# A change to a kernel

A Trainium2 kernel in Tile. Each change is traced through the code before it is run; then its result is given, and at the end why.

## The inputs

From the reference program:

~~~python
D_MODEL = 2048
BATCH = 1
SEQ = 512
DEPTH = 2
N_MIXERS = 2
NORM_EPS = 1e-6
ATT_HEADS = 16
ATT_HEAD_DIM = 128
ATT_WIDTH = ATT_HEADS * ATT_HEAD_DIM
IDX_HEADS = 16
IDX_HEAD_DIM = 64
TOPK_MAX = 256
Q_BLOCK = 128
A_IN = 4 * ATT_WIDTH + IDX_HEADS * IDX_HEAD_DIM + IDX_HEAD_DIM + IDX_HEADS
REL_BUCKETS = 32
REL_MAX_DIST = 128
SSM_EXPAND = 2
SSM_INNER = SSM_EXPAND * D_MODEL
SSM_HEAD_DIM = 64
SSM_HEADS = SSM_INNER // SSM_HEAD_DIM
SSM_GROUPS = 8
SSM_STATE = 128
SSM_CONV = 4
SSM_CHUNK = 128
SSM_CONV_CH = SSM_INNER + 2 * SSM_GROUPS * SSM_STATE
B_IN = SSM_INNER + SSM_CONV_CH + SSM_HEADS
N_A_LAYERS = (DEPTH + N_MIXERS - 1) // N_MIXERS
N_B_LAYERS = DEPTH // N_MIXERS
kernel_name = "hybrid_dsa_ssd_interleaved"
_drawn_inputs = setup_inputs
def setup_inputs(seed: int = 0) -> dict:
    key = jax.random.key(seed)
    ks = jax.random.split(key, 16)
    f32 = jnp.float32
    x = jax.random.normal(ks[0], (BATCH, SEQ, D_MODEL), f32)
    norm_w = 1.0 + 0.02 * jax.random.normal(ks[1], (DEPTH, D_MODEL), f32)
    a_w_in = jax.random.normal(ks[2], (N_A_LAYERS, D_MODEL, A_IN), f32) * D_MODEL ** -0.5
    a_w_out = jax.random.normal(ks[3], (N_A_LAYERS, ATT_WIDTH, D_MODEL), f32) * ATT_WIDTH ** -0.5
    rel_bias = 0.5 * jax.random.normal(ks[4], (REL_BUCKETS, ATT_HEADS), f32)
    b_w_in = jax.random.normal(ks[5], (N_B_LAYERS, D_MODEL, B_IN), f32) * D_MODEL ** -0.5
    b_conv_w = jax.random.normal(ks[6], (N_B_LAYERS, SSM_CONV, SSM_CONV_CH), f32) * SSM_CONV ** -0.5
    b_conv_b = 0.01 * jax.random.normal(ks[7], (N_B_LAYERS, SSM_CONV_CH), f32)
    dt0 = jnp.exp(jax.random.uniform(ks[8], (N_B_LAYERS, SSM_HEADS), f32,
                                     math.log(1e-3), math.log(1e-1)))
    b_dt_bias = dt0 + jnp.log(-jnp.expm1(-dt0))
    b_a_log = jnp.log(jax.random.uniform(ks[9], (N_B_LAYERS, SSM_HEADS), f32, 1.0, 16.0))
    b_d = 1.0 + 0.1 * jax.random.normal(ks[10], (N_B_LAYERS, SSM_HEADS), f32)
    b_norm_w = 1.0 + 0.02 * jax.random.normal(ks[11], (N_B_LAYERS, SSM_INNER), f32)
    b_w_out = jax.random.normal(ks[12], (N_B_LAYERS, SSM_INNER, D_MODEL), f32) * SSM_INNER ** -0.5
    final_norm_w = 1.0 + 0.02 * jax.random.normal(ks[13], (D_MODEL,), f32)
    return {"x": x, "norm_w": norm_w, "a_w_in": a_w_in, "a_w_out": a_w_out, "rel_bias": rel_bias,
            "b_w_in": b_w_in, "b_conv_w": b_conv_w, "b_conv_b": b_conv_b, "b_dt_bias": b_dt_bias,
            "b_a_log": b_a_log, "b_d": b_d, "b_norm_w": b_norm_w, "b_w_out": b_w_out,
            "final_norm_w": final_norm_w}
def setup_inputs(seed=0):
    import zlib
    import numpy as np
    out = dict(_drawn_inputs(seed))
    spreads = {}
    factors = {'b_conv_b': 5.589, 'b_norm_w': 4.043, 'final_norm_w': 2.774}
    for name, (base, spread) in spreads.items():
        noise = np.random.default_rng([zlib.crc32(name.encode()), seed]).standard_normal(out[name].shape)
        drawn = base * np.exp(spread * noise) if base else spread * noise
        out[name] = __import__('jax').numpy.asarray(drawn.astype(out[name].dtype))
    for name, factor in factors.items():
        out[name] = (out[name] * factor).astype(out[name].dtype)
    return out
~~~

## The kernel

This version passes the check below. Parts that the changes do not touch are left out, as marked.

~~~python
import math
from contextlib import ExitStack
import numpy as np
import concourse.bass as bass
import concourse.tile as tile
from concourse import mybir
from concourse._compat import with_exitstack
F32 = mybir.dt.float32
F32R = mybir.dt.float32r
AF = mybir.ActivationFunctionType
ALU = mybir.AluOpType
AX = mybir.AxisListType.X
P = 128
S = 512
D = 2048
KD = D // P
NB = S // P
HA = 16
HI = 64
TOPK = 128
EPS = 1e-6
INNER = 4096
KI = INNER // P
HB = 64
G = 8
STATE = 128
LEAD = 3
HOP = 2
WARM = 10
NEG = -1e30
FILL = -1e37
GONE = -3e38
C_NW0, C_NW1, C_FW, C_BNW, C_CW, C_CB, C_D = 0, 16, 32, 48, 80, 272, 320
NCOLS = 352
@with_exitstack
def kernel_body(
# ... lines 37 to 45 left out
    wbo: bass.AP,
    cols_in: bass.AP,
    heads_in: bass.AP,
    rel_in: bass.AP,
    onehot_in: bass.AP,
    outT: bass.AP,
):
    nc = tc.nc
    ve, sc, te, gp, sy = nc.vector, nc.scalar, nc.tensor, nc.gpsimd, nc.sync
    const = ctx.enter_context(tc.tile_pool(name="const", bufs=1))
    raw_pool = ctx.enter_context(tc.tile_pool(name="raw", bufs=3))
    slots = ctx.enter_context(tc.tile_pool(name="slots", bufs=86))
    small = ctx.enter_context(tc.tile_pool(name="small", bufs=24))
    banks = ctx.enter_context(tc.tile_pool(name="banks", bufs=4, space=bass.MemoryType.PSUM))
    dram = ctx.enter_context(tc.tile_pool(name="dram", bufs=1, space=bass.MemoryType.DRAM))
    ctx.enter_context(tc.manual_schedule())
    def T(name, dt=F32):
        return slots.tile([P, S], dt, tag="u", name=name)
    def SM(name, n=4):
        return small.tile([P, 4], F32, tag="sm", name=name)[:, :n]
    def PS(name):
        return banks.tile([P, S], F32, tag="s", name=name)
    def PS2(name):
        return late_banks[0].tile([P, 2, S], F32, tag="y", name=name)
    early_banks = [ExitStack()]
    early_banks.append(early_banks[0].enter_context(
        tc.tile_pool(name="banks_a", bufs=4, space=bass.MemoryType.PSUM)))
    late_banks = []
    def PSA(name):
        return early_banks[1].tile([P, S], F32, tag="a", name=name)
    def change_banks():
        early_banks[0].close()
        late_banks.append(ctx.enter_context(tc.tile_pool(name="banks_b", bufs=2, space=bass.MemoryType.PSUM)))
    def f(ap):
        return ap.bitcast(F32)
    def mul(out, a, b):
        ve.tensor_tensor(out=out, in0=a, in1=b, op=ALU.mult)
    def add(out, a, b):
        ve.tensor_tensor(out=out, in0=a, in1=b, op=ALU.add)
    def sub(out, a, b):
        ve.tensor_tensor(out=out, in0=a, in1=b, op=ALU.subtract)
    def split(hi, lo, src):
        sc.copy(out=hi, in_=src)
        yield HOP
        sub(lo, src, f(hi))
    def split_scaled(name, src, col):
        hi, lo = T(name + "h", F32R), T(name + "l", F32R)
        sc.activation(out=hi, in_=src, func=AF.Copy, scale=col)
        yield HOP
        ve.scalar_tensor_tensor(out=lo, in0=src, scalar=col, in1=f(hi), op0=ALU.mult, op1=ALU.subtract)
        return hi, lo
    ones = const.tile([P, P], F32, name="ones")
    ve.memset(ones, 1.0)
    warm = PS("warm")
    for _ in range(WARM):
        te.matmul(warm[:, :P], ones, ones, start=True, stop=True)
    def keep_warm(n):
        w = PS("warm")
        for _ in range(n):
            te.matmul(w[:, :P], ones, ones, start=True, stop=True)
    cols = const.tile([P, NCOLS], F32, name="cols")
    heads = const.tile([HB, 2], F32, name="heads")
    nw0 = const.tile([P, KD], F32, name="nw0")
    sy.dma_start(out=nw0, in_=cols_in[:, C_NW0:C_NW1])
    def cols_load():
        sy.dma_start(out=cols, in_=cols_in)
    def scale_cols():
        ve.tensor_scalar(out=cols[:, C_CW:C_D], in0=cols[:, C_CW:C_D], scalar1=0.5, scalar2=None, op0=ALU.mult)
    def col(base, k):
        if base == C_NW0:
            return nw0[:, k : k + 1]
        return cols[:, base + k : base + k + 1]
    ident = const.tile([P, P], F32, name="ident")
    tri = const.tile([P, P], F32, name="tri")
    cmax = const.tile([P, P], F32, name="cmax")
    m0 = const.tile([P, P], F32, name="m0")
    ve.memset(cmax, 3e38)
    ve.memset(m0, 0.0)
    gp.affine_select(out=ident, in_=ones, pattern=[[1, P]], compare_op=ALU.is_equal, fill=0.0,
                     base=0, channel_multiplier=-1)
    gp.affine_select(out=tri, in_=ones, pattern=[[1, P]], compare_op=ALU.is_ge, fill=0.0,
                     base=0, channel_multiplier=-1)
    gp.affine_select(out=cmax, in_=cmax, pattern=[[-1, P]], compare_op=ALU.is_ge, fill=FILL,
                     base=0, channel_multiplier=1)
    gp.affine_select(out=m0, in_=m0, pattern=[[-1, P]], compare_op=ALU.is_ge, fill=NEG,
                     base=0, channel_multiplier=1)
    rbc = const.tile([P, S], F32, name="rbc")
    rcol = const.tile([P, 4], F32, name="rcol")
    sc.copy(out=rcol, in_=ones[:, :4])
    qscale = const.tile([P, 4], F32, name="qscale")
    iwc = const.tile([P, NB, HA], F32, name="iwc")
    dt_tok = const.tile([P, NB, HB], F32, name="dt_tok")
    aloc = const.tile([P, NB, HB], F32, name="aloc")
    dtd = const.tile([P, 2, HB], F32, name="dtd")
    negA = const.tile([HB, 1], F32, name="negA")
    threads = []
    now = [0]
    def spawn(gen, delay=1):
        threads.append([now[0] + delay, gen])
    def run(gen):
        if gen is not None:
            spawn(gen, 0)
            step_threads()
    def step_threads():
        for th in list(threads):
            while th[0] <= now[0]:
                try:
                    th[0] = now[0] + max(next(th[1]) or 1, 1)
                except StopIteration:
                    threads.remove(th)
                    break
    class Dense:
        def __init__(self, src, ncol, nk, operand, evac, t0=0, t1=S, packed=False, early=None,
                     order=None, keep=(), given=None, bank=None):
            self.bank = bank
            self.order = list(order or range(nk // 4))
            self.keep, self.given = keep, given
            self.src, self.ncol, self.nk, self.operand, self.evac = src, ncol, nk, operand, evac
            self.t0, self.t1, self.packed, self.early = t0, t1, packed, early
            self.raw = {}
            self.w = {}
        def load(self, c, eng=sy):
            r = raw_pool.tile([P, 16 * P], F32, tag="raw", name="raw")
            src = self.src if self.nk == 16 else self.src[c]
            eng.dma_start(out=r[:, : 16 * self.ncol], in_=src.rearrange("p k j -> p (k j)"))
            n = 4 * self.ncol
            for u in range(4):
                self.raw[4 * c + u] = r[:, u * n : (u + 1) * n]
        def split_hi(self, u):
            n = 4 * self.ncol
            if self.given and u in self.given.keep:
                return
            if self.packed:
                w = T("wp", F32R).rearrange("p (k j) -> p k j", k=4)
                self.w[u] = [w[:, :, : self.ncol], w[:, :, self.ncol : 2 * self.ncol], w[:, :, : 2 * self.ncol]]
            else:
                self.w[u] = [T(nm, F32R)[:, :n].rearrange("p (k j) -> p k j", k=4) for nm in ("wh", "wl")]
            sc.copy(out=self.w[u][0], in_=self.raw[u].rearrange("p (k j) -> p k j", k=4))
        def split_lo(self, u):
            if self.given and u in self.given.keep:
                return
            hi, lo = self.w[u][:2]
            sub(lo, self.raw.pop(u).rearrange("p (k j) -> p k j", k=4), f(hi))
        def mm(self, u, kk):
            first = u == self.order[0] and kk == 0
            if first:
                self.acc = self.bank() if self.bank else PS("acc")
            ts, m = slice(self.t0, self.t1), self.ncol
            out = self.acc[:, : self.t1 - self.t0]
            held = self.given.w if self.given and u in self.given.keep else self.w
            w = [a[:, kk] for a in held[u]]
            k = 4 * u + kk
            xh, xl = self.operand(k)
            last = u == self.order[-1] and kk == 3
            if self.packed:
                te.matmul(out[: 2 * m], w[2], xh[:, ts], start=first, stop=last, skip_group_check=True)
                te.matmul(out[:m], w[0], xl[:, ts], start=False, stop=last, skip_group_check=True)
            else:
                te.matmul(out[:m], w[0], xh[:, ts], start=first, stop=False)
                te.matmul(out[:m], w[0], xl[:, ts], start=False, stop=False)
                te.matmul(out[:m], w[1], xh[:, ts], start=False, stop=last)
            if kk == 3 and u not in self.keep:
                del held[u]
            if last:
                run(self.evac(out if self.packed else out[:m]))
    class TokenMajor:
        given, early = None, None
        def __init__(self, src, operand, evac):
            self.src, self.operand, self.evac, self.nk = src, operand, evac, 64
            self.raw, self.w = {}, {}
        def load(self, c, eng=sy):
            r = raw_pool.tile([P, 16 * P], F32, tag="raw", name="raw")
            eng.dma_start(out=r, in_=self.src[c].rearrange("p k j -> p (k j)"))
            for u in range(4):
                self.raw[4 * c + u] = r[:, u * S : (u + 1) * S]
        def split_hi(self, u):
            self.w[u] = [T("wh", F32R), T("wl", F32R)]
            sc.copy(out=self.w[u][0], in_=self.raw[u])
        def split_lo(self, u):
            sub(self.w[u][1], self.raw.pop(u), f(self.w[u][0]))
        def mm(self, u, b):
            if u == 0 and b == 0:
                self.acc = [PSA("vacc") for _ in range(NB)]
            wh, wl = self.w[u]
            xh, xl = self.operand(u)
            bs, out = slice(b * P, (b + 1) * P), self.acc[b]
            te.matmul(out, xh[:, bs], wh, start=u == 0, stop=False)
            te.matmul(out, xh[:, bs], wl, start=False, stop=False)
            te.matmul(out, xl[:, bs], wh, start=False, stop=u == 15)
            if b == NB - 1:
                del self.w[u]
            if u == 15:
                run(self.evac(out, b))
    class FourTiles:
        given, early, nk = None, True, 64
        def __init__(self, src, evacs, t0):
            self.src, self.evacs, self.t0 = src, evacs, t0
            self.raw, self.w = {}, {}
        def load(self, k):
            load_x(k)
            if k < 4:
                self.raw[k] = T("rawu").rearrange("p (t j) -> p t j", t=4)
                sy.dma_start(out=self.raw[k], in_=self.src[:4, :, k].rearrange("t p j -> p t j"))
            elif k % 4 == 0:
                r = raw_pool.tile([P, 16 * P], F32, tag="raw", name="raw").rearrange("p (t k j) -> p t k j", t=4, k=4)
                sy.dma_start(out=r, in_=self.src[:4, :, k : k + 4].rearrange("t p k j -> p t k j"))
                for i in range(4):
                    self.raw[k + i] = r[:, :, i]
        def split_hi(self, k):
            self.x = prep_x(k)
            next(self.x)
            self.w[k] = [T("wh", F32R), T("wl", F32R)]
            sc.copy(out=self.cut(self.w[k][0]), in_=self.raw[k])
        def split_lo(self, k):
            for _ in self.x:
                pass
            hi, lo = self.w[k]
            sub(self.cut(lo), self.raw.pop(k), f(self.cut(hi)))
        def cut(self, w):
            return w.rearrange("p (t j) -> p t j", t=4)
        def mm(self, k, t):
            if k == 0 and t == 0:
                self.acc = [PSA("acc4")[:, : S - self.t0] for _ in range(4)]
            wh, wl = [a[:, t * P : (t + 1) * P] for a in self.w[k]]
            xh, xl = [a[:, self.t0 :] for a in xhl[k]]
            te.matmul(self.acc[t], wh, xh, start=k == 0, stop=False)
            te.matmul(self.acc[t], wh, xl, start=False, stop=False)
            te.matmul(self.acc[t], wl, xh, start=False, stop=k == KD - 1)
            if t == 3:
                del self.w[k]
            if k == KD - 1:
                run(self.evacs[t](self.acc[t]))
    tiles = []
    units = []
    hooks = {}
    def dense(src, ncol, nk, operand, evac, **kw):
        d = Dense(src, ncol, nk, operand, evac, **kw)
        tiles.append(d)
        if d.early is None:
            for u in d.order:
                units.append((d, u))
        return d
    def at_unit(idx, fn):
        hooks.setdefault(idx, []).append(fn)
    def rms_chain(acc, count, want_cols, done):
        ss = PS("ss")
        for b in range(NB):
            te.matmul(ss[:, b : b + 1], acc[:, b * P : (b + 1) * P], ones[:, 0:1], start=True, stop=True)
        r = yield from rsqrt_cols(ss[:, :4], count)
        yield 4
        bc = PS("bc")
        for b in range(NB):
            te.matmul(bc[:, b * P : (b + 1) * P], r[:, b : b + 1].to_broadcast([P, P]), ident,
                      start=True, stop=True)
        ve.tensor_copy(out=rbc, in_=bc)
        if want_cols:
            ve.tensor_copy(out=rcol, in_=r)
        if done:
            done()
    def rsqrt_cols(ss, count):
        n = ss.shape[1]
        v, r, t = SM("v", n), SM("r", n), SM("t", n)
        ve.tensor_scalar(out=v, in0=ss, scalar1=1.0 / count, scalar2=EPS, op0=ALU.mult, op1=ALU.add)
        sc.activation(out=t, in_=v, func=AF.Sqrt)
        yield HOP
        ve.reciprocal(out=r, in_=t)
        mul(t, r, r)
        ve.scalar_tensor_tensor(out=t, in0=t, scalar=-0.5, in1=v, op0=ALU.mult, op1=ALU.mult)
        ve.scalar_tensor_tensor(out=r, in0=t, scalar=1.5, in1=r, op0=ALU.add, op1=ALU.mult)
        return r
    class SquareSum:
        def __init__(self):
            self.acc = None
        def push(self, x):
            q = T("sq")
            sc.activation(out=q, in_=x, func=AF.Square)
            yield HOP
            if self.acc is None:
                self.acc = q
            else:
                add(self.acc, self.acc, q)
    xf, xhl = {}, {}
    def load_x(k):
        xf[k] = T("x")
        sy.dma_start(out=xf[k], in_=xT[k])
    def prep_x(k):
        xhl[k] = yield from split_scaled("x", xf[k], col(C_NW0, k))
    opA = lambda k: xhl[k]
    sum0 = SquareSum()
    def square_x():
        for k in range(KD):
            yield from sum0.push(xf.pop(k))
            yield 1
        yield 4
        yield from rms_chain(sum0.acc, D, True, after_rms0)
    def after_rms0():
        ve.tensor_scalar(out=qscale, in0=rcol, scalar1=P ** -0.5, scalar2=None, op0=ALU.mult)
    bias_scr = dram.tile([HA, P * 385], F32, name="bias_scr")
    def bias_setup():
        rel, oh = T("rel"), T("oh")
        sy.dma_start(out=rel[:32, :HA], in_=rel_in)
        sy.dma_start(out=oh[:32, :384], in_=onehot_in)
        yield 16
        r = PS("r")
        te.matmul(r[:HA, :384], rel[:32, :HA], oh[:32, :384], start=True, stop=True)
        rs, c0 = T("rs"), SM("c0", 1)
        ve.tensor_copy(out=c0[:HA], in_=r[:HA, 0:1])
        ve.tensor_scalar(out=rs[:HA, :384], in0=r[:HA, :384], scalar1=c0[:HA], scalar2=None, op0=ALU.subtract)
        dst = bias_scr.rearrange("h (p m) -> h p m", m=385)[:, :, 0:384]
        for g in range(4):
            sy.dma_start(out=dst[:, 32 * g : 32 * g + 32], in_=rs[:HA, None, :384].to_broadcast([HA, 32, 384]))
            yield 24
    def bias_load(h):
        b = T("bias")
        src = bias_scr[h : h + 1, 127 : 127 + P * 384]
        src = src.rearrange("o (p m) -> (o p) m", m=384)[:, 0:256]
        sy.dma_start(out=b[:, :256], in_=src)
        return b[:, :256]
    iqhl = {}
    ikhl = []
    score = {}
    sel = {}
    def evac_iq(t):
        def go(ps):
            a, b = T("iqa", F32R), T("iqb", F32R)
            for q, h, l in ((a, slice(0, HI), slice(HI, P)), (b, slice(HI, P), slice(0, HI))):
                sc.copy(out=q[h, :384], in_=ps[h])
                yield HOP
                sub(q[l, :384], ps[h], f(q[h, :384]))
            iqhl[t] = (a, b)
        return go
    def evac_idx(ps):
        ik, iw = T("ik"), T("iw")
        mul(ik[:HI], ps[:HI], rbc[:HI])
        mul(iw[HI : HI + HA], ps[HI : HI + HA], rbc[HI : HI + HA])
        hi, la, lb = T("ikh", F32R), T("ikla", F32R), T("iklb", F32R)
        ve.memset(f(la[HI:]), 0.0)
        ve.memset(f(lb[:HI]), 0.0)
        yield 1
        yield from split(hi[:HI], la[:HI], ik[:HI])
        sy.dma_start(out=f(hi[HI:]), in_=f(hi[:HI]))
        sy.dma_start(out=f(lb[HI:]), in_=f(la[:HI]))
        ikhl.extend([hi, la, lb])
        spawn(index_thread(iw), 14)
    def index_thread(iw):
        pt = PS("iwt")
        for b in range(NB):
            te.transpose(pt[:, b * HA : (b + 1) * HA], iw[HI : HI + HA, b * P : (b + 1) * P],
                         ident[HI : HI + HA, HI : HI + HA])
        ve.tensor_tensor(out=iwc, in0=pt[:, : NB * HA].rearrange("p (b h) -> p b h", h=HA),
                         in1=rcol[:, :, None].to_broadcast([P, NB, HA]), op=ALU.mult)
        ve.tensor_scalar(out=iwc, in0=iwc, scalar1=(HA * HI) ** -0.5, scalar2=None, op0=ALU.mult)
        yield 1
        hi, *los = ikhl
        for i in range(1, NB):
            w = (i + 1) * P
            s = T("score")
            score[i] = s
            for h in range(HA):
                q = iqhl[h // 2][h % 2]
                qs = slice((i - 1) * P, i * P)
                ps = PS("dots") if h % 3 == 2 else PSA("dots")
                te.matmul(ps[:, :w], q[:, qs], hi[:, :w], start=True, stop=False)
                te.matmul(ps[:, :w], q[:, qs], los[h % 2][:, :w], start=False, stop=True)
                rl = T("relu")
                yield 1
                sc.activation(out=rl[:, :w], in_=ps[:, :w], func=AF.Relu)
                yield HOP
                if h == 0:
                    ve.tensor_scalar(out=s[:, :w], in0=rl[:, :w], scalar1=iwc[:, i, h : h + 1], scalar2=None,
                                     op0=ALU.mult)
                else:
                    ve.scalar_tensor_tensor(out=s[:, :w], in0=rl[:, :w], scalar=iwc[:, i, h : h + 1],
                                            in1=s[:, :w], op0=ALU.mult, op1=ALU.add)
            dg = s[:, i * P : w]
            ve.tensor_tensor(out=dg, in0=dg, in1=cmax, op=ALU.min)
            spawn(topk_thread(i, w))
        iqhl.clear()
        ikhl.clear()
    def topk_thread(i, w):
        s = score.pop(i)
        for r in range(TOPK // 8):
            m8 = small.tile([P, 8], F32, tag="m8", name="m8")
            ve.max(out=m8, in_=s[:, :w])
            ve.match_replace(out=s[:, :w], in_to_replace=m8, in_values=s[:, :w], imm_value=GONE)
            yield i + 1
        ve.tensor_scalar(out=s[:, :w], in0=s[:, :w], scalar1=-2e38, scalar2=NEG, op0=ALU.is_gt, op1=ALU.mult)
        sel[i] = s
    silu_g, o_wait, og, oghl = {}, {}, {}, {}
    qhl, khl, vhl, bias_t = {}, {}, {}, {}
    def silu_from(ps, out):
        zr, t = T("zr"), T("th")
        ve.scalar_tensor_tensor(out=zr, in0=ps, scalar=0.5, in1=rbc, op0=ALU.mult, op1=ALU.mult)
        yield 1
        sc.activation(out=t, in_=zr, func=AF.Tanh)
        yield HOP
        ve.scalar_tensor_tensor(out=out, in0=t, scalar=1.0, in1=zr, op0=ALU.add, op1=ALU.mult)
    def evac_g(h):
        def go(ps):
            s = T("silug")
            yield from silu_from(ps, s)
            if h in o_wait:
                o = o_wait.pop(h)
                mul(o, o, s)
                og[h] = o
            else:
                silu_g[h] = s
        return go
    def evac_q(h):
        def go(ps):
            hi, lo = T("qh", F32R), T("ql", F32R)
            bias_t[h] = bias_load(h)
            yield from split(hi, lo, ps)
            qhl[h] = (hi, lo)
        return go
    def evac_k(h):
        def go(ps):
            kf, hi, lo = T("kf"), T("kh", F32R), T("kl", F32R)
            mul(kf, ps, rbc)
            yield 1
            yield from split(hi, lo, kf)
            k0 = T("k0", F32R)[:, : 2 * P]
            yield 1
            yield from split(k0[:, :P], k0[:, P:], kf[:, :P])
            khl[h] = (hi, lo, k0)
            spawn(head_thread(h), 3)
        return go
    def evac_v(grp):
        def go(ps, b):
            hi, lo = T("vh", F32R), T("vl", F32R)
            vhl[grp, b] = (hi, lo)
            sc.activation(out=hi, in_=ps, func=AF.Copy, scale=rcol[:, b : b + 1])
            yield HOP
            ve.scalar_tensor_tensor(out=lo, in0=ps, scalar=rcol[:, b : b + 1], in1=f(hi), op0=ALU.mult,
                                    op1=ALU.subtract)
        return go
    def head_thread(h):
# ... lines 483 to 485 left out
        la, lb, lc = T("la"), T("lb"), T("lc")
        prob = {3: la, 0: lb[:, :P], 2: lb[:, P:], 1: lc[:, : 2 * P]}
        for grp in ((3,), (2,), (1, 0)):
            ps = PS("sps")
            for i in grp:
                w = (i + 1) * P
                o = ps[:, :w]
# ... lines 493 to 500 left out
            yield 2
            for i in grp:
                w = (i + 1) * P
                o = ps[:, :w] if i else ps[:, 256 : 256 + P]
                l = prob[i]
                nm, sm = SM("nm", 1), SM("sm", 1)
                ve.scalar_tensor_tensor(out=l[:, :w], in0=o, scalar=qscale[:, i : i + 1],
                                        in1=(sel[i][:, :w] if i else m0), op0=ALU.mult, op1=ALU.add)
                if i == 0:
                    ve.scalar_tensor_tensor(out=l[:, :P], in0=ps[:, 256 + P :], scalar=qscale[:, :1], in1=l[:, :P],
                                            op0=ALU.mult, op1=ALU.add)
                if i:
                    add(l[:, w - 2 * P : w], l[:, w - 2 * P : w], bias)
                else:
                    add(l[:, :P], l[:, :P], bias[:, P:])
                yield 1
                ve.tensor_reduce(out=nm, in_=l[:, :w], op=ALU.max, axis=AX, negate=True)
                yield 1
                sc.activation(out=l[:, :w], in_=l[:, :w], func=AF.Exp, bias=nm, accum_out=sm)
                yield HOP
                ve.reciprocal(out=sm, in_=sm)
                ve.tensor_scalar(out=l[:, :w], in0=l[:, :w], scalar1=sm, scalar2=None, op0=ALU.mult)
            yield 1
        yield 2
        pt = {}
        for grp in ((2, 3), (1,), (0,)):
            ps = PS("ptp")
            n = 0
            hi, lo = T("pth", F32R), T("ptl", F32R)
            for j in grp:
                for i in range(j, NB):
                    te.transpose(ps[:, n + (i - j) * P : n + (i - j + 1) * P],
                                 prob[i][:, j * P : (j + 1) * P], ident)
                w = (NB - j) * P
                pt[j] = (hi[:, n : n + w], lo[:, n : n + w])
                n += w
            yield 2
            if 3 in grp:
                pt[3] = hi[:, 2 * P :]
                sc.copy(out=hi[:, :n], in_=ps[:, :n])
                yield HOP
                sub(lo[:, : 2 * P], ps[:, : 2 * P], f(hi[:, : 2 * P]))
                sub(hi[:, n:], ps[:, 2 * P : n], f(hi[:, 2 * P : n]))
            else:
                yield from split(hi[:, :n], lo[:, :n], ps[:, :n])
            yield 1
        yield 3
        o, o3 = PS("av"), PS("av3")
        for j in range(NB):
            hs = slice((h % 4) * P, (h % 4 + 1) * P)
            vh, vl = vhl[h // 4, j]
            if j == NB - 1:
                te.matmul(o3[:, : 2 * P], vh[:, hs], pt[j], start=True, stop=False)
                te.matmul(o3[:, :P], vl[:, hs], pt[j][:, :P], start=False, stop=True)
                if h % 4 == 3:
                    del vhl[h // 4, j]
                break
            ph, pl = pt[j]
            te.matmul(o[:, j * P :], vh[:, hs], ph, start=j == 0, stop=False, skip_group_check=True)
            te.matmul(o[:, j * P :], vh[:, hs], pl, start=False, stop=False, skip_group_check=True)
            te.matmul(o[:, j * P :], vl[:, hs], ph, start=False, stop=j == NB - 2, skip_group_check=True)
            if h % 4 == 3:
                del vhl[h // 4, j]
        res = T("og")
        yield 2
        t3 = T("t3")[:, : 2 * P]
        sc.copy(out=t3, in_=o3[:, : 2 * P])
        yield HOP
        add(t3[:, :P], t3[:, :P], t3[:, P:])
        add(o[:, 3 * P :], o[:, 3 * P :], t3[:, :P])
        if h in silu_g:
            mul(res, o, silu_g.pop(h))
            og[h] = res
        else:
            sc.copy(out=res, in_=o)
            o_wait[h] = res
    def og_convert_thread():
        for h in range(HA):
            while h not in og:
                yield 1
            x = og.pop(h)
            hi, lo = T("ogh", F32R), T("ogl", F32R)
            yield from split(hi, lo, x)
            oghl[h] = (hi, lo)
        sel.clear()
    x1_scr = dram.tile([KD, P, S], F32, name="x1_scr")
    xres, x1hl = {}, {}
    sum1 = SquareSum()
    def res_load(src, j):
        xres[j] = T("xres")
        sy.dma_start(out=xres[j], in_=src[j])
    def evac_oa(j):
        def go(ps):
            x1 = xres.pop(j)
            add(x1, x1, ps)
            sy.dma_start(out=x1_scr[j], in_=x1)
            if j + 2 < KD:
                res_load(xT, j + 2)
            if j < KD - 1:
                yield 1
            x1hl[j] = yield from split_scaled("x1", x1, col(C_NW1, j))
            yield from sum1.push(x1)
            if j == KD - 1:
                oghl.clear()
                spawn(rms_chain(sum1.acc, D, False, None), 8)
        return go
    r_scr = dram.tile([HB, 768], F32, name="r_scr")
    dt_ready = [False]
    def evac_dt(ps):
        H = slice(0, HB)
        v, v2 = T("dtv")[H], T("dtl")[H]
        sc.copy(out=v2, in_=ps[HB:])
        yield HOP
        add(v, v2, ps[H])
        mul(v, v, rbc[H])
        yield 2
        ve.tensor_scalar(out=v, in0=v, scalar1=heads[:, 0:1], scalar2=None, op0=ALU.add)
        a, u, z, w, pz = T("a")[H], T("uu")[H], T("z")[H], T("w")[H], T("pz")[H]
        yield 1
        sc.activation(out=a, in_=v, func=AF.Abs)
        yield 1
        sc.activation(out=u, in_=a, func=AF.Exp, scale=-1.0)
        yield HOP
        ve.tensor_scalar(out=z, in0=u, scalar1=2.0, scalar2=None, op0=ALU.add)
        for c in range(2 * NB):
            yield 2
            ve.reciprocal(out=w[:, c * 64 : (c + 1) * 64], in_=z[:, c * 64 : (c + 1) * 64])
# ... lines 628 to 631 left out
        ve.tensor_scalar(out=pz, in0=w, scalar1=1.0 / 15, scalar2=1.0 / 13, op0=ALU.mult, op1=ALU.add)
# ... lines 633 to 637 left out
        ve.tensor_scalar(out=v, in0=v, scalar1=0.0, scalar2=None, op0=ALU.max)
        yield 3
        dt = T("dt")[H]
        ve.scalar_tensor_tensor(out=dt, in0=pz, scalar=2.0, in1=v, op0=ALU.mult, op1=ALU.add)
        sc.activation(out=negA, in_=heads[:, 1:2], func=AF.Exp)
        yield HOP
        ve.tensor_scalar(out=negA, in0=negA, scalar1=-1.0, scalar2=None, op0=ALU.mult)
        ad, one = a, u
        ve.tensor_scalar(out=ad, in0=dt, scalar1=negA, scalar2=None, op0=ALU.mult)
        ve.memset(one, 1.0)
        yield 3
        scans = []
        for c in range(NB):
            t = T("scan")[H]
            n = S - c * P
            ve.tensor_tensor_scan(out=t[:, :n], data0=one[:, :n], data1=ad[:, c * P :], initial=0.0,
                                  op0=ALU.mult, op1=ALU.add)
            scans.append(t)
            yield 2
        r0, r1, r2, r3 = scans
        for o, src in ((0, r0[:, : 2 * P]), (256, r2[:, : 2 * P]), (512, r1[:, :P]), (640, r3[:, :P])):
            sy.dma_start(out=r_scr[:, o : o + src.shape[1]], in_=src)
        yield 8
        pt = PS("dtp")
        for c in range(NB):
            te.transpose(pt[:, c * HB : (c + 1) * HB], dt[:, c * P : (c + 1) * P], ident[H, H])
            te.transpose(pt[:, 256 + c * HB : 256 + (c + 1) * HB], scans[c][:, :P], ident[H, H])
        yield 2
        ve.tensor_copy(out=dt_tok, in_=pt[:, :256].rearrange("p (c h) -> p c h", h=HB))
        ve.tensor_copy(out=aloc, in_=pt[:, 256:].rearrange("p (c h) -> p c h", h=HB))
        end = PS("end")
        for c, last in ((0, 2 * P - 1), (1, P - 1)):
            te.matmul(end[:, c * HB : (c + 1) * HB], scans[c][:, last : last + 1].to_broadcast([HB, P]), ident[H, H],
                      start=True, stop=True)
        yield 2
        ve.tensor_tensor(out=dtd, in0=end[:, : 2 * HB].rearrange("p (c h) -> p c h", h=HB), in1=aloc[:, :2],
                         op=ALU.subtract)
        yield 1
        sc.activation(out=dtd, in_=dtd, func=AF.Exp)
        yield HOP
        ve.tensor_tensor(out=dtd, in0=dtd, in1=dt_tok[:, :2], op=ALU.mult)
        dt_ready[0] = True
# ... lines 680 to 686 left out
        sc.activation(out=hh, in_=rw, func=AF.Identity, scale=col(C_CW, 4 * ct + 3), bias=col(C_CB, ct))
# ... lines 688 to 693 left out
        sc.activation(out=t, in_=hh, func=AF.Tanh)
        yield HOP
        ve.scalar_tensor_tensor(out=out, in0=t, scalar=1.0, in1=hh, op0=ALU.add, op1=ALU.mult)
# ... lines 697 to 733 left out
        ve.tensor_tensor(out=cut(cba)[:, 0:4:2], in0=cut(pa)[:, 0:4:2], in1=tri2, op=ALU.mult)
        sc.copy(out=cut(cba)[:, 1:4:2], in_=cut(pa)[:, 1:4:2])
        cbl = T("cbl")
        sc.copy(out=cut(cbl)[:, :2], in_=cut(pb)[:, 1:4:2])
        yield 2
        add(cut(cbl)[:, :2], cut(cbl)[:, :2], cut(pb)[:, 0:4:2])
        ve.tensor_tensor(out=cut(cbb)[:, :2], in0=cut(cbl)[:, :2], in1=tri2, op=ALU.mult)
        yield 2
        pt = PS("bt")
# ... lines 743 to 749 left out
    def evac_x(p):
        def go(ps):
            v = T("xs")
            yield from conv_silu(ps, p, v)
            xs[p] = v
        return go
    def evac_z(p):
        def go(ps):
            v = T("zs")
            yield from silu_from(ps, v)
            zs[p] = v
            yield from try_yg(p)
        return go
    yg_scr = dram.tile([KI, P, S], F32, name="yg_scr")
    sum2 = SquareSum()
    SPILL = 24
    def try_yg(p):
        if p in zs and p in yy:
            y = yy.pop(p)
            mul(y, y, zs.pop(p))
            if p < SPILL:
                sy.dma_start(out=yg_scr[p], in_=y)
                yg[p] = None
            else:
                yg[p] = y
            yield 1
            yield from sum2.push(y)
    def bc_load(p):
        ts = []
        for m in range(3):
            t = T("bc")
            src = r_scr[2 * p : 2 * p + 2, 256 * m : 256 * (m + 1)]
            sy.dma_start(out=t.rearrange("p (e l) -> p e l", e=2), in_=src[None].to_broadcast([P, 2, 256]))
            ts.append(t)
        bcl[p] = ts
    heads2 = lambda a: a.rearrange("p (c e d) -> p c e d", e=2, d=64)
    xst, sth = {}, {}
    def xst_make(p):
        xst[p] = PS("xst")
        for c in range(NB):
            te.transpose(xst[p][:, c * P : (c + 1) * P], xs[p][:, c * P : (c + 1) * P], ident)
# ... lines 791 to 795 left out
        ps = xst.pop(p)
# ... lines 797 to 799 left out
        ve.tensor_tensor(out=heads2(v), in0=heads2(ps), in1=dt_tok[:, :, hs, None].to_broadcast([P, NB, 2, 64]),
                         op=ALU.mult)
        ve.tensor_tensor(out=heads2(d2), in0=heads2(ps[:, :256]),
                         in1=dtd[:, :, hs, None].to_broadcast([P, 2, 2, 64]), op=ALU.mult)
# ... lines 804 to 818 left out
        hi, lo = T("xd2h", F32R), T("xd2l", F32R)
# ... lines 820 to 832 left out
    def yoff_make(p):
        sh, sl, ch, cl = sth.pop(p)
        yo = PS("yo")
        for e in range(2):
            o, es = yo[:, 256 * e : 256 * e + 256], slice(e * P, (e + 1) * P)
            te.matmul(o, sh[:, es], ch[:, 256:], start=True, stop=False)
            te.matmul(o, sh[:, es], cl[:, 256:], start=False, stop=False)
            te.matmul(o, sl[:, es], ch[:, 256:], start=False, stop=True)
        return yo
    BLOCK = (0, 2, None)
# ... lines 843 to 859 left out
        sc.activation(out=t, in_=t, func=AF.Exp, scale=-1.0)
        yield HOP
        ve.tensor_tensor(out=t3, in0=t3, in1=cb[:, None, :].to_broadcast([P, 2, 256]), op=ALU.mult)
# ... lines 863 to 928 left out
    PACE = 11
# ... lines 930 to 958 left out
    def yg_reload(p):
        if yg[p] is None:
            ygr[p] = T("ygr")
            sy.dma_start(out=ygr[p], in_=yg_scr[p])
        else:
            ygr[p] = yg[p]
    def yg_convert(p):
        yghl[p] = yield from split_scaled("yg", ygr.pop(p), col(C_BNW, p))
    x2 = {}
    sum3 = SquareSum()
    def residual_ob(t, ps, j, ts):
        mul(t, ps, rbc[:, ts])
        add(t, t, xres[j][:, ts])
    def evac_ob(j):
        def go(ps):
            t = half_of_two() if j >= KD - 5 else T("x2")
            residual_ob(t, ps, j, slice(0, S))
            del xres[j]
            if j + 2 < KD:
                res_load(x1_scr, j + 2)
            yield 1
            yield from sum3.push(t)
            sc.activation(out=t, in_=t, func=AF.Copy, scale=col(C_FW, j))
            x2[j] = t
        return go
    def evac_last(half):
        def go(ps):
            j = KD - 1
            ts = slice(256 * half, 256 * half + 256)
            if half == 0:
# ... lines 989 to 993 left out
            sc.activation(out=t, in_=t, func=AF.Copy, scale=col(C_FW, j))
            yield HOP if half else 6
            ss = PS("ss")
            for sq, base in ((sum3.acc, ts.start), (q, 0)):
                if half and sq is q:
                    keep_warm(4)
                for b in range(2):
                    te.matmul(ss[:, b : b + 1], sq[:, base + b * P : base + (b + 1) * P], ones[:, 0:1],
                              start=sq is sum3.acc and b == 0, stop=sq is q, skip_group_check=True)
            if half:
                keep_warm(4)
            r = yield from rsqrt_cols(ss[:, :2], D)
            yield 1 if half else 6
            bc = PS("bc")
            for b in range(2):
                te.matmul(bc[:, b * P : (b + 1) * P], r[:, b : b + 1].to_broadcast([P, P]), ident,
                          start=True, stop=True)
            rf = T("rf")[:, :256]
            if not half:
                sc.copy(out=rf, in_=bc[:, :256])
                yield 1
            for j in range(0, KD, 2):
                o = T("out")
                for e in range(2):
                    mul(o[:, 256 * e : 256 * e + 256], x2[j + e][:, ts],
                        bc[:, :256] if half and j + e < KD - 5 else rf)
                if half and j == 0:
                    sc.copy(out=rf, in_=bc[:, :256])
                sy.dma_start(out=outT[j : j + 2, :, ts].rearrange("j p l -> p j l"),
                             in_=o.rearrange("p (j l) -> p j l", j=2))
                yield 1 if half else 2
        return go
    def mark():
        return len(units)
    both = []
    def half_of_two():
        if not both:
            a = PS2("acc2")
            both.extend([a[:, 0], a[:, 1]])
        return both.pop(0)
    first = FourTiles(wa, [evac_iq(t) for t in range(4)], P)
    for k in range(KD):
        units.append((first, k))
    for t in range(4, 8):
        dense(wa[t], P, 16, opA, evac_iq(t), t0=P)
    dense(wai, 80, 16, opA, evac_idx)
    for h in range(12):
        dense(wa[8 + h], P, 16, opA, evac_g(h))
    for h in range(HA):
        if h % 4 == 0:
            d = TokenMajor(wav[h // 4], opA, evac_v(h // 4))
            tiles.append(d)
            for u in range(16):
                units.append((d, u))
        bank = (lambda: PSA("acca")) if h % 4 in (1, 2) else None
        dense(wa[24 + 2 * h], P, 16, opA, evac_q(h), bank=bank)
        dense(wa[25 + 2 * h], P, 16, opA, evac_k(h), bank=bank)
    u_fill_a = mark()
    for h in range(12, HA):
        dense(wa[8 + h], P, 16, opA, evac_g(h))
    u_out_a = mark()
    for j in range(KD):
        dense(wao[j], P, 16, lambda k: oghl[k], evac_oa(j))
    u_b = mark()
# ... lines 1058 to 1071 left out
    u_out_b = mark()
    for j in range(KD - 1):
        dense(wbo[j], P, 32, opO, evac_ob(j))
    first_half = dense(wbo[KD - 1], P, 32, opO, evac_last(0), t1=256, keep=(4, 5, 6, 7))
    dense(wbo[KD - 1], P, 32, opO, evac_last(1), t0=256, order=range(7, -1, -1), given=first_half)
    u_end = mark()
    at_unit(36, lambda: spawn(bias_setup(), 0))
# ... lines 1079 to 1081 left out
    at_unit(u_b - 16, change_banks)
    at_unit(u_b - 4, lambda: sy.dma_start(out=heads, in_=heads_in))
    at_unit(u_b, lambda: spawn(ssd_thread(), 1))
    EARLY = 18
    def convert_thread():
# ... lines 1087 to 1090 left out
        for p in range(KI):
            while p >= EARLY and now[0] < 4 * (u_out_b - 3):
                yield 1
            while p not in yg:
                yield 1
            while nxt < KI and nxt in yg and nxt <= p + 3:
                yg_reload(nxt)
                nxt += 1
            spawn(yg_convert(p), 0)
            if p < EARLY:
                yield 4
            else:
                yield 1
    at_unit(u_out_b - 24, lambda: spawn(convert_thread(), 0))
    at_unit(u_out_b + 5, lambda: spawn(rms_chain(sum2.acc, INNER, False, x1hl.clear), 0))
    at_unit(u_out_b + 1, lambda: [res_load(x1_scr, j) for j in range(2)])
    chunks = [(d, c) for d in tiles if d.early is None for c in range(1 if d.given else d.nk // 16)]
    nxt_chunk = [0]
    def load_next(eng=sy):
        if nxt_chunk[0] < len(chunks):
            d, c = chunks[nxt_chunk[0]]
            d.load(c, eng)
            nxt_chunk[0] += 1
    def split_now(i):
        d, u = units[i]
        d.split_hi(u)
        d.split_lo(u)
    for k in range(KD):
        first.load(k)
        if k == 11:
            cols_load()
    for _ in range(3):
        load_next()
    for i in range(LEAD):
        split_now(i)
    at_unit(20, scale_cols)
    for i in range(u_end):
        j = i + LEAD
        for kk in range(4):
            now[0] = 4 * i + kk
            if j < u_end and kk == 0:
                units[j][0].split_hi(units[j][1])
            if j < u_end and kk == 2:
                units[j][0].split_lo(units[j][1])
                if units[j][1] % 4 == 3 and units[j][0].early is None and not units[j][0].given:
                    load_next()
            if kk == 0:
                for fn in hooks.get(i, []):
                    fn()
            step_threads()
            units[i][0].mm(units[i][1], kk)
    now[0] += 1
# ... lines 1143 to 1145 left out
def _rel_onehot():
    n = np.maximum(255 - np.arange(384), 0)
    nf = np.maximum(n, 1).astype(np.float32)
    large = 16 + (np.log(nf / np.float32(16)) / np.float32(math.log(8.0)) * np.float32(16)).astype(np.int32)
    bucket = np.where(n < 16, n, np.minimum(large, 31))
    return (bucket[None, :] == np.arange(32)[:, None]).astype(np.float32)
def _tiled(w):
    k, n = w.shape
    return np.ascontiguousarray(w.reshape(k // P, P, n // P, P).transpose(2, 1, 0, 3))
def _cols(v):
    return np.ascontiguousarray(v.reshape(-1, P).T)
def kernel(**inputs):
# ... lines 1158 to 1163 left out
    a = v["a_w_in"][0]
    w = HA * P
    qk = _np.stack([a[:, i * w : (i + 1) * w].reshape(D, HA, P) for i in range(2)], axis=2)
    main = _np.concatenate([a[:, 4 * w : 4 * w + 1024], a[:, 3 * w : 4 * w], qk.reshape(D, 2 * w)], axis=1)
    wv = a[:, 2 * w : 3 * w].reshape(4, 4, P, 4, S)
# ... lines 1169 to 1173 left out
    arrays = {
        "xT": _np.ascontiguousarray(v["x"][0].T).reshape(KD, P, S),
        "wa": _tiled(main),
        "wav": _np.ascontiguousarray(wv.transpose(3, 0, 2, 1, 4)),
        "wai": _np.ascontiguousarray(idx.reshape(KD, P, 80).transpose(1, 0, 2)),
        "wao": _tiled(v["a_w_out"][0]),
        "wb": _tiled(b[:, :nb]),
        "wbd": _np.ascontiguousarray(b[:, nb:].reshape(KD, P, HB).transpose(1, 0, 2)),
        "wbo": _np.ascontiguousarray(
            v["b_w_out"][0].reshape(2, KD, P, KD, P).transpose(3, 0, 2, 1, 4)),
        "cols": _np.ascontiguousarray(_np.concatenate(
            [_cols(v["norm_w"][0]), _cols(v["norm_w"][1]), _cols(v["final_norm_w"]), _cols(v["b_norm_w"][0]),
             conv_w, _cols(v["b_conv_b"][0]), _cols(dexp)], axis=1)),
        "heads": _np.ascontiguousarray(_np.stack([v["b_dt_bias"][0], v["b_a_log"][0]], axis=1)),
        "rel": _np.ascontiguousarray(v["rel_bias"]),
        "onehot": _rel_onehot(),
    }
    nc = _bacc.Bacc("TRN2", target_bir_lowering=False, num_devices=1)
    args = [nc.dram_tensor(n, x.shape, _mybir.dt.from_np(x.dtype), kind="ExternalInput").ap()
            for n, x in arrays.items()]
    args.append(nc.dram_tensor("out_0_dram", (KD, P, S), F32, kind="ExternalOutput").ap())
# ... lines 1195 to 1200 left out
~~~

## The check

Each version is built for the chip and then run in the instruction-level simulator with its race detector on. The run must end, and the outputs must be finite and agree with the reference within bounds. A version can fail by a data race, a semaphore race, a deadlock, NaN or inf, wrong values, a read of memory that it has not written, or a refusal by the build. The simulator fills memory that was never written with NaN and refuses most reads of bytes that still belong to an earlier tile. Tile gives a tile its slot at its first write; tiles of one tag take their slots in the order in which the code first writes them, while other ready work may be reordered; a deadlock over slots is found when the kernel is built.

## Change 1, to the kernel above

~~~diff
--- before.py
+++ after.py
@@ -106,7 +106,7 @@
     cols = const.tile([P, NCOLS], F32, name="cols")
     heads = const.tile([HB, 2], F32, name="heads")
     nw0 = const.tile([P, KD], F32, name="nw0")
-    sy.dma_start(out=nw0, in_=cols_in[:, C_NW0:C_NW1])
+    sc.dma_start(out=nw0, in_=cols_in[:, C_NW0:C_NW1])
     def cols_load():
         sy.dma_start(out=cols, in_=cols_in)
     def scale_cols():
@@ -131,7 +131,7 @@
                      base=0, channel_multiplier=1)
     rbc = const.tile([P, S], F32, name="rbc")
     rcol = const.tile([P, 4], F32, name="rcol")
-    sc.copy(out=rcol, in_=ones[:, :4])
+    ones_r = const.tile([P, P], F32R, name="ones_r")
     qscale = const.tile([P, 4], F32, name="qscale")
     iwc = const.tile([P, NB, HA], F32, name="iwc")
     dt_tok = const.tile([P, NB, HB], F32, name="dt_tok")
@@ -245,7 +245,7 @@
             load_x(k)
             if k < 4:
                 self.raw[k] = T("rawu").rearrange("p (t j) -> p t j", t=4)
-                sy.dma_start(out=self.raw[k], in_=self.src[:4, :, k].rearrange("t p j -> p t j"))
+                sc.dma_start(out=self.raw[k], in_=self.src[:4, :, k].rearrange("t p j -> p t j"))
             elif k % 4 == 0:
                 r = raw_pool.tile([P, 16 * P], F32, tag="raw", name="raw").rearrange("p (t k j) -> p t k j", t=4, k=4)
                 sy.dma_start(out=r, in_=self.src[:4, :, k : k + 4].rearrange("t p k j -> p t k j"))
@@ -292,11 +292,15 @@
         for b in range(NB):
             te.matmul(ss[:, b : b + 1], acc[:, b * P : (b + 1) * P], ones[:, 0:1], start=True, stop=True)
         r = yield from rsqrt_cols(ss[:, :4], count)
-        yield 4
+        dg, dh, dl = T("dg"), T("dgh", F32R), T("dgl", F32R)
+        ve.tensor_tensor(out=dg.rearrange("p (b j) -> p b j", j=P), in0=ident[:, None, :].to_broadcast([P, NB, P]),
+                         in1=r[:, :, None].to_broadcast([P, NB, P]), op=ALU.mult)
+        yield 1
+        yield from split(dh, dl, dg)
+        yield 1
         bc = PS("bc")
-        for b in range(NB):
-            te.matmul(bc[:, b * P : (b + 1) * P], r[:, b : b + 1].to_broadcast([P, P]), ident,
-                      start=True, stop=True)
+        te.matmul(bc, ones_r, dh, start=True, stop=False)
+        te.matmul(bc, ones_r, dl, start=False, stop=True)
         ve.tensor_copy(out=rbc, in_=bc)
         if want_cols:
             ve.tensor_copy(out=rcol, in_=r)
@@ -346,8 +350,13 @@
         sy.dma_start(out=rel[:32, :HA], in_=rel_in)
         sy.dma_start(out=oh[:32, :384], in_=onehot_in)
         yield 16
+        relh, rell, ohr = T("relh", F32R)[:32, :HA], T("rell", F32R)[:32, :HA], T("ohr", F32R)[:32, :384]
+        sc.copy(out=ohr, in_=oh[:32, :384])
+        yield from split(relh, rell, rel[:32, :HA])
+        yield 1
         r = PS("r")
-        te.matmul(r[:HA, :384], rel[:32, :HA], oh[:32, :384], start=True, stop=True)
+        te.matmul(r[:HA, :384], relh, ohr, start=True, stop=False)
+        te.matmul(r[:HA, :384], rell, ohr, start=False, stop=True)
         rs, c0 = T("rs"), SM("c0", 1)
         ve.tensor_copy(out=c0[:HA], in_=r[:HA, 0:1])
         ve.tensor_scalar(out=rs[:HA, :384], in0=r[:HA, :384], scalar1=c0[:HA], scalar2=None, op0=ALU.subtract)
@@ -523,27 +532,31 @@
             yield 1
         yield 2
         pt = {}
-        for grp in ((2, 3), (1,), (0,)):
-            ps = PS("ptp")
-            n = 0
-            hi, lo = T("pth", F32R), T("ptl", F32R)
-            for j in grp:
-                for i in range(j, NB):
-                    te.transpose(ps[:, n + (i - j) * P : n + (i - j + 1) * P],
-                                 prob[i][:, j * P : (j + 1) * P], ident)
-                w = (NB - j) * P
-                pt[j] = (hi[:, n : n + w], lo[:, n : n + w])
-                n += w
+        for run_of in (((2, 3), (1,)), ((0,),)):
+            done = []
+            for grp in run_of:
+                ps = PS("ptp")
+                n = 0
+                hi, lo = T("pth", F32R), T("ptl", F32R)
+                for j in grp:
+                    for i in range(j, NB):
+                        te.transpose(ps[:, n + (i - j) * P : n + (i - j + 1) * P],
+                                     prob[i][:, j * P : (j + 1) * P], ident)
+                    w = (NB - j) * P
+                    pt[j] = (hi[:, n : n + w], lo[:, n : n + w])
+                    n += w
+                done.append((grp, ps, n, hi, lo))
             yield 2
-            if 3 in grp:
-                pt[3] = hi[:, 2 * P :]
-                sc.copy(out=hi[:, :n], in_=ps[:, :n])
-                yield HOP
-                sub(lo[:, : 2 * P], ps[:, : 2 * P], f(hi[:, : 2 * P]))
-                sub(hi[:, n:], ps[:, 2 * P : n], f(hi[:, 2 * P : n]))
-            else:
-                yield from split(hi[:, :n], lo[:, :n], ps[:, :n])
-            yield 1
+            for grp, ps, n, hi, lo in done:
+                if 3 in grp:
+                    pt[3] = hi[:, 2 * P :]
+                    sc.copy(out=hi[:, :n], in_=ps[:, :n])
+                    yield HOP
+                    sub(lo[:, : 2 * P], ps[:, : 2 * P], f(hi[:, : 2 * P]))
+                    sub(hi[:, n:], ps[:, 2 * P : n], f(hi[:, 2 * P : n]))
+                else:
+                    yield from split(hi[:, :n], lo[:, :n], ps[:, :n])
+                yield 1
         yield 3
         o, o3 = PS("av"), PS("av3")
         for j in range(NB):
@@ -1115,7 +1128,10 @@
         d, u = units[i]
         d.split_hi(u)
         d.split_lo(u)
-    for k in range(KD):
+    first.load(0)
+    sc.copy(out=rcol, in_=ones[:, :4])
+    sc.copy(out=ones_r, in_=ones)
+    for k in range(1, KD):
         first.load(k)
         if k == 11:
             cols_load()
~~~

### Trace

1. The hunks in order.
 - `nw0` load moves from the `sy` queue to the `sc` queue.
 - The early `rcol` copy goes; `ones_r` [128,128] F32R joins `const`, 512 B per partition.
 - The four `rawu` loads move to the `sc` queue.
 - `rms_chain`: new slot tiles `dg`, `dh`, `dl` (tag "u"); `bc` now comes from two 512-wide F32R matmuls.
 - `bias_setup`: new `relh`, `rell`, `ohr` (tag "u"); one F32 matmul becomes two F32R ones.
 - `head_thread`: groups (2,3) and (1,) are transposed together into two "s" banks, then (0,).
 - Prologue: `first.load(0)`, the `rcol` and `ones_r` copies, then loads 1 to 15.

2. DMA queues. Is a DMA from ACT legal, and is its data waited for? The Trainium skill's DMA page lists SP and ACT as the two HWDGE issuers for plain copies. `rawu` tiles are still written by one DMA each and read by `sc.copy(out=self.cut(self.w[k][0]), in_=self.raw[k])` and the later `sub`. The framework tracks those tiles, so the waits use completion semaphores, not queue order. `nw0` is read through `col(C_NW0, k)` in `split_scaled`, equally tracked. Neither DMA waits for a reused slot, so ACT is not blocked by one at the start.

3. Prologue order. Loads run k=0, then 1..15; `k == 11` is still met and `cols_load()` is issued once. Raw tiles are still first written at k=4, 8, 12 and then by `load_next` three times, the same order as before. Does anything read `rcol` or `ones_r` before their copies? `rcol` readers are `after_rms0`, `index_thread` and `evac_v`, all after `rms_chain` writes it. `ones_r` is read only in `rms_chain`, which runs from the unit loop, after `sc.copy(out=ones_r, in_=ones)`. `ones` is memset much earlier. Closed by emission order plus tracking.

4. SBUF space. Slots 86*2048 = 176128; raw 3*8192 = 24576. Const before: five [P,P] tiles 2560, cols 1408, rbc 2048, iwc 256, dt_tok 1024, aloc 1024, dtd 512, nw0 64, and heads, rcol, qscale, negA at 32 each = 128, giving 9024. Small with 32 B rounding: 24*32 twice = 1536. Sum 211264, plus 512 gives 211776. Against about 212,800, about 1,000 B remain. The printed allocations fit; left-out lines print no further constants to add.

5. `rms_chain` values. `dg[p, b, j] = ident[p, j] * r[p, b]`, so block b is the diagonal of column b. `ones_r.T @ dg` gives element (m, b*128+j) = r[j, b]. Formerly `r[:, b].to_broadcast` as lhsT with `ident` as rhs gave the sum over p of r[p, b]*ident[p, j] = r[j, b]. Same result. For j=0, b=0: r[0,0]; b=3, j=127: r[127,3]. The hi part rounds, `dl` carries the remainder, and 1.0 is exact. The output is 512 fp32 columns, one bank; start on the first matmul, stop on the second.

6. `rms_chain` operands and timing. `dg` is F32 from DVE, two SBUF inputs both starting at partition 0. `dh` is written as F32R by ACT and `dl` as F32R by DVE, the same form as weight splits. Old delay before `bc` was 4; new is 1 + HOP 2 + 1 = 4. For the third call at `u_out_b + 5`, step 20: rsqrt 2 plus 4 puts `rbc` near step 26; the first `evac_ob` comes at step 31. No consumer is emitted ahead of its `rbc`.

7. Slots at the three calls. First: xhl 32, iq 16 at most, weights 8, squares 2, new 3, about 61. Second: x1hl 32, weights 8, a few from starting threads, well below 86. Third: yghl 64, weights 8, xres 2, acc 1, new 3, about 78; x2 tiles begin only after it, and `dg`, `dh`, `dl` then have no readers left. Does x1hl overlap the 64? Its last readers are matmuls of unit u_out_b-1, before this call at unit +5. No cycle is found.

8. `bias_setup`. At unit 36 the live count is near 32 + 16 + 5 + 8, plus rel, oh and four more: under 75 with index tiles. `relh` is [32,16], `ohr` [32,384], output r[:16,:384]: contraction 32, 1536 B, one bank. `split` reads only `rel[:32, :HA]`, exactly the DMA-written bytes; `ohr` likewise. One-hot values are exact in F32R and `rell` carries the remainder of rel, so the values hold. Does a 32-row, 16-column F32R matmul break a rule? The Trainium skill states no such limit; the array is 32-row sub-arrays and the operands start at partition 0. The scratch writes end about step 144+16+3+72 = 235, unit 59; the first `bias_load` is at about unit 103.

9. `head_thread` indices. Run 1, grp (2,3): j=2 puts i=2,3 at 0 and 128, n=256; j=3 puts i=3 at 256, n=384. grp (1,): columns 0..383. Each entry of `done` saves its own `ps, n, hi, lo`. `pt[3] = hi[:, 2 * P :]` is 256 wide: 256..383 hi, and `hi[:, n:]` = 384..511 the low part, both written before `av3`. Run 2, grp (0,): 512 columns. All four `pt` entries exist before `for j in range(NB)`.

10. "s" banks, four of them. Does holding two `ptp` banks exhaust them? Taking the left-out lines of `head_thread` to add no yields, steps from thread start are: sps at 0–2, 7–9, 14–20; both ptp at 27, read through 31 and 34; third ptp 35–39; av 43–47 and av3 43–45. The next head starts at 32: then second ptp, sps and the dense acc are three. At 46 (next head's 14): av, sps, acc are three. Formerly av was live 45–49 and av3 45–47, so there were four.

11. Acc transitions need checking too. Next-q to next-k occurs near rel 7–9: two accs and sps are three; the previous head is near rel 40, where the old third ptp was live and the new one is read by 39. Later transition near rel 39: k's acc is read at once by `mul(kf, ps, rbc)`. At rel 27–31 only A, B and one acc are live. The pending readers of A and B sit on ACT and DVE and depend only on transposes already queued, so no PE write waits on a later PE instruction.

12. Thread order and slots. Total delay drops from 15 to 13 for every head alike, so head h still finishes before h+1, and `del vhl` at h%4==3 stays last. Six pth/ptl tiles were already live together; only the third pair starts earlier, and ends earlier.

13. Weighing. No certain fault is found. The riskiest new access is the pair of simultaneous `ptp` banks on the four-bank tag, closed by the count in steps 10 and 11; next is the 512 B constant, closed by the about 1,000 B left. Left-out parts of `head_thread` leave some doubt on exact steps. The forecast is that it passes.

Verdict before the run: it passes the check (chance of passing: 86 in 100).

### Result

The version passed the check. It also gave the right result on a Trainium2 chip.

## Why change 1 passed

A near version read memory that it had not written, or went out of bounds:

~~~text
RuntimeError: Attempt to read data for sbuf tensor ones_r_110 (id: 16) accessed memory that's uninitialized
~~~

From that version to this one:

~~~diff
--- before.py
+++ after.py
@@ -352,5 +352,4 @@
         yield 16
         relh, rell, ohr = T("relh", F32R)[:32, :HA], T("rell", F32R)[:32, :HA], T("ohr", F32R)[:32, :384]
-        sc.copy(out=ones_r, in_=ones)
         sc.copy(out=ohr, in_=oh[:32, :384])
         yield from split(relh, rell, rel[:32, :HA])
@@ -1132,4 +1131,5 @@
     first.load(0)
     sc.copy(out=rcol, in_=ones[:, :4])
+    sc.copy(out=ones_r, in_=ones)
     for k in range(1, KD):
         first.load(k)
~~~

The easiest thing to break is the first use of `ones_r`. All three `rms_chain` calls now read it in `te.matmul(bc, ones_r, dh, start=True, stop=False)`. The passing version writes it in the prologue, with `sc.copy(out=ones_r, in_=ones)` after `first.load(0)`, before the unit loop emits anything.

The near version put that copy in `bias_setup`, after `yield 16`. That generator is spawned at unit 36, so the copy came at step 144 + 16 = 160. The call that spawns `square_x` is not printed, but its deadline is. `first` takes units 0 to 15, the next four tiles 16 to 31, and `wai` 32 to 35. `evac_idx` therefore runs at step 143 and reads `rbc`, which only `rms_chain` writes. The `bc` matmuls thus came before the copy, and the message names `ones_r` as uninitialized. The rule comes from the check: a plain matmul, like the `bc` one here, may not read an operand in memory never written. Dependency tracking follows the emitted order and cannot supply a write emitted later.

The values also hold. Block b of `dg` is the diagonal of column b of `r`, so `ones_r` transposed times `dg` gives r[j, b] in every row, as before. `dl` carries the rounding remainder, and the delay before `bc` is still 1 + 2 + 1 = 4.

The trace in hindsight. The forecast was right. Step 3 decided it: the `ones_r` copy is emitted before the unit loop that holds every reader. It did not work out the step 143 deadline.

Step 8 is false in "235, unit 59": step 235 lies in unit 58 (4*58 + 3), still far ahead of unit 103.

Step 12 is false in "only the third pair starts earlier": the second pair's first copy also moves, from head step 34 to 32, while the third's moves from 39 to 37.

Step 11 is false in "near rel 39: k's acc": on its own count, with no value tile between, `evac_k` runs at rel -9 and 23, and the tile that ends at rel 7 and again at 39 is a q tile. Its accumulator is read by `split`, whose `sub` comes HOP steps later, so this is the q-to-k case of rel 7–9 over again.

Steps 4, 7, 8 and 10 rested partly on left-out lines or estimates: further constants, slot counts, the last readers of `x1hl`, and yields in `head_thread`. The pass settles that space, slots and the four "s" banks suffice, and that the 32-row F32R matmul builds. The separate chip result was right too.

To carry over. When a change introduces a constant tile shared by several generators, compute the emission step of its write and of its earliest reader, using a printed consumer as the deadline when the spawn is not shown.
